# A change to a kernel

A Trainium2 kernel in Tile. Each change is traced through the code before it is run; then its result is given, and at the end why.

## The inputs

From the reference program:

~~~python
D_MODEL = 1024
BATCH = 1
SEQ = 256
DEPTH = 2
GRID_W = 64
CTX_LEN = 256
MLA_HEADS = 8
MLA_NOPE = 64
MLA_ROPE = 32
MLA_QK = MLA_NOPE + MLA_ROPE
MLA_V = 64
Q_LORA = 256
KV_LORA = 128
GQA_HEADS = 8
GQA_KV_HEADS = 2
GQA_GROUP = GQA_HEADS // GQA_KV_HEADS
GQA_HD = 64
N_EXPERTS = 16
N_GROUPS = 4
EXPERTS_PER_GROUP = N_EXPERTS // N_GROUPS
TOP_K = 2
FF_EXPERT = 512
FF_SHARED = 512
ROPE_THETA = 10000.0
EPS = 1e-6
Q_BLOCK = 128
IN_SIZES = (Q_LORA, KV_LORA, MLA_ROPE, GQA_HEADS * GQA_HD, GQA_KV_HEADS * GQA_HD, GQA_KV_HEADS * GQA_HD, 2 * D_MODEL)
IN_COLS = Q_LORA + KV_LORA + MLA_ROPE + GQA_HEADS * GQA_HD + 2 * GQA_KV_HEADS * GQA_HD + 2 * D_MODEL
kernel_name = 'hybrid_mla_gqa_grouped_moe_dit_block'
_drawn_inputs = setup_inputs
def setup_inputs(seed: int = 0) -> dict:
    key = jax.random.key(seed)
    ks = jax.random.split(key, 32)
    f32 = jnp.float32
    def nrm(k, shape, fan_in, mult=1.0):
        return jax.random.normal(k, shape, f32) * (mult * fan_in ** -0.5)
    def gain(k, shape):
        return 1.0 + 0.02 * jax.random.normal(k, shape, f32)
    L = DEPTH
    return {
        'x': jax.random.normal(ks[0], (BATCH, SEQ, D_MODEL), f32),
        'c': jax.random.normal(ks[1], (BATCH, D_MODEL), f32),
        'ctx': jax.random.normal(ks[2], (BATCH, CTX_LEN, D_MODEL), f32),
        'c_ctx': jax.random.normal(ks[3], (D_MODEL,), f32),
        'w_mod': nrm(ks[4], (L, D_MODEL, 6 * D_MODEL), D_MODEL, 0.5),
        'b_mod': 0.02 * jax.random.normal(ks[5], (L, 6 * D_MODEL), f32),
        'g_attn': gain(ks[6], (L, D_MODEL)),
        'g_ffn': gain(ks[7], (L, D_MODEL)),
        'w_in': nrm(ks[8], (L, D_MODEL, IN_COLS), D_MODEL),
        'g_cq': gain(ks[9], (L, Q_LORA)),
        'w_uq': nrm(ks[10], (L, Q_LORA, MLA_HEADS * MLA_QK), Q_LORA),
        'g_ckv': gain(ks[11], (L, KV_LORA)),
        'w_ukv': nrm(ks[12], (L, KV_LORA, MLA_HEADS * (MLA_NOPE + MLA_V)), KV_LORA),
        'g_qa': gain(ks[13], (L, MLA_QK)),
        'g_ka': gain(ks[14], (L, MLA_QK)),
        'g_qb': gain(ks[15], (L, GQA_HD)),
        'g_kb': gain(ks[16], (L, GQA_HD)),
        'w_oa': nrm(ks[17], (L, MLA_HEADS * MLA_V, D_MODEL), MLA_HEADS * MLA_V),
        'w_ob': nrm(ks[18], (L, GQA_HEADS * GQA_HD, D_MODEL), GQA_HEADS * GQA_HD),
        'w_out': nrm(ks[19], (L, D_MODEL, D_MODEL), D_MODEL),
        'w_router': nrm(ks[20], (D_MODEL, N_EXPERTS), D_MODEL),
        'b_router': 0.01 * jax.random.normal(ks[21], (N_EXPERTS,), f32),
        'w_e_gate': nrm(ks[22], (L, N_EXPERTS, D_MODEL, FF_EXPERT), D_MODEL),
        'w_e_up': nrm(ks[23], (L, N_EXPERTS, D_MODEL, FF_EXPERT), D_MODEL),
        'w_e_down': nrm(ks[24], (L, N_EXPERTS, FF_EXPERT, D_MODEL), FF_EXPERT),
        'w_s_gate': nrm(ks[25], (L, D_MODEL, FF_SHARED), D_MODEL),
        'w_s_up': nrm(ks[26], (L, D_MODEL, FF_SHARED), D_MODEL),
        'w_s_down': nrm(ks[27], (L, FF_SHARED, D_MODEL), FF_SHARED),
    }
def setup_inputs(seed=0):
    import zlib
    import numpy as np
    out = dict(_drawn_inputs(seed))
    spreads = {}
    factors = {'g_attn': 8.0,
     'g_cq': 8.0,
     'g_ckv': 8.0,
     'g_qa': 8.0,
     'g_ka': 8.0,
     'g_qb': 8.0,
     'g_kb': 8.0}
    for name, (base, spread) in spreads.items():
        noise = np.random.default_rng([zlib.crc32(name.encode()), seed]).standard_normal(out[name].shape)
        drawn = base * np.exp(spread * noise) if base else spread * noise
        out[name] = jnp.asarray(drawn.astype(out[name].dtype))
    for name, factor in factors.items():
        out[name] = (out[name] * factor).astype(out[name].dtype)
    return out
~~~

## The kernel

This version passes the check below. Parts that the changes do not touch are left out, as marked.

~~~python
import math
from contextlib import ExitStack
import numpy as np
import concourse.bass as bass
import concourse.tile as tile
from concourse import mybir
from concourse.masks import make_identity
F32 = mybir.dt.float32
F32R = mybir.dt.float32r
I32 = mybir.dt.int32
AF = mybir.ActivationFunctionType
ALU = mybir.AluOpType
AX = mybir.AxisListType
PSUM = bass.MemoryType.PSUM
P = 128
D = 1024
KC = D // P
SEQ = 256
CTXN = 256
DEPTH = 2
GRID_W = 64
NH = 8
NOPE = 64
ROPE = 32
QK = NOPE + ROPE
HD = 64
KVL = 128
NE = 16
NG = 4
EPG = NE // NG
FF = 512
EPS = 1e-6
SCALE_A = QK ** -0.5
SCALE_B = HD ** -0.5
SLOTS = (128, 64)
AHEAD = 3
NOROW = 4096
CH = 2048
class Stream:
    def __init__(self, tc, raw, parts=(), size=CH):
        self.nc, self.size = tc.nc, size
        self.rp = [p for p, n in raw for _ in range(n)]
        self.sp = [p for p, n in parts for _ in range(n)]
        self.nr = self.ns = 0
    def raw(self, src, kc, n):
        v = self.rp[self.nr % len(self.rp)].tile([P, CH], F32, tag="raw", name="raw")[:, :kc * n]
        self.nr += 1
        v = v.rearrange("p (k n) -> p k n", k=kc)
        self.nc.sync.dma_start(out=v, in_=src.rearrange("(k p) n -> p k n", p=P))
        return v
    def parts(self, n):
        hp, lp = self.sp[self.ns % len(self.sp)]
        self.ns += 1
        return (hp.tile([P, self.size], F32R, tag="hi", name="hi")[:, :n],
                lp.tile([P, self.size], F32R, tag="lo", name="lo")[:, :n])
    def load(self, src, kc, n):
        nc = self.nc
        v = self.raw(src, kc, n)
        st = min(kc, self.size // n)
        out = []
        for k0 in range(0, kc, st):
            h, lo = (a.rearrange("p (k n) -> p k n", k=st) for a in self.parts(st * n))
            nc.scalar.copy(out=h, in_=v[:, k0:k0 + st])
            nc.vector.tensor_tensor(out=lo, in0=v[:, k0:k0 + st], in1=h.bitcast(F32), op=ALU.subtract)
            out += [(h[:, k], lo[:, k]) for k in range(st)]
        return out
def build(tc, I, out, dbg=None):
    nc = tc.nc
    es = ExitStack()
    def pool(st, name, bufs=1, **kw):
        if kw.get("space") is None:
            kw["reuse_waits"] = "tile"
        return st.enter_context(tc.tile_pool(name=name, bufs=bufs, **kw))
# ... lines 74 to 80 left out
    TT = nc.vector.tensor_tensor
    TS = nc.vector.tensor_scalar
    GT = nc.gpsimd.tensor_tensor
    ACT = nc.scalar.activation
    def mm_bank(name="mm"):
        turn[0] = (turn[0] + 1) % 5
        return (ps if turn[0] in (1, 3) else pq).tile([P, 512], F32, tag="mm", name=name)
    def m2_bank(name="mm"):
        return ps.tile([P, 512], F32, tag="mm", name=name)
    def sc_bank(name="sc"):
        return pq.tile([P, 512], F32, tag="mm", name=name)
    def tr_bank(name="tr"):
        return pt.tile([P, 512], F32, tag="tr", name=name)
    def f(ap):
        return ap.bitcast(F32)
    def ct(shape, name, dt=F32):
        return cp.tile([P] + list(shape), dt, name=name)
# ... lines 98 to 113 left out
    iota_r = ct([P], "iota_r")
    nc.gpsimd.iota(iota_r, pattern=[[1, P]], base=0, channel_multiplier=0, allow_small_or_imprecise_dtypes=True)
# ... lines 116 to 123 left out
    xs = pool(es, "xs", side="right").tile([P, 4, D], F32, name="xs")
# ... lines 125 to 129 left out
    rows = ip.tile([P, P], F32, name="rows")
# ... lines 131 to 142 left out
    for l in range(DEPTH):
        ACT(cs32[:, l, :, 2 * l:2 * l + 2], cols[:, 0:16].rearrange("p (s k) -> p k s", s=2), AF.Silu)
    def gcol(l, k0, n):
        return cols[:, k0 + l * n:k0 + (l + 1) * n]
    TL = (512, 256)
    frows = [dp.tile([TL[l], D], F32, name=f"frows{l}") for l in range(DEPTH)]
    yrows = [dp.tile([2 * TL[l], D], F32, name=f"yrows{l}") for l in range(DEPTH)]
    NBLK = [TL[l] // SLOTS[l] for l in range(DEPTH)]
    tabd = [dp.tile([NBLK[l] - 1, NE * SLOTS[l] // P, P, 3], I32, name=f"tabd{l}") for l in range(DEPTH)]
    sgd = [dp.tile([16, P, TL[l]], F32, name=f"sgd{l}") for l in range(DEPTH)]
    sp = pool(es, "small", 2)
    rawp = (pool(es, "raw", 4), 4)
    def part_pools(st, name, n):
        return ((pool(st, "hi" + name, n), pool(st, "lo" + name, n)), n)
    xst = {}
    def mm3(o, ah, al, bh, bl, start, stop):
        nc.tensor.matmul(o, ah, bh, start=start, stop=False)
        nc.tensor.matmul(o, ah, bl, start=False, stop=False)
        nc.tensor.matmul(o, al, bh, start=False, stop=stop)
    def split(h, lo, src):
        nc.scalar.copy(out=h, in_=src)
        TT(out=lo, in0=src, in1=f(h), op=ALU.subtract)
    def rstd_of(dst, ss, n):
        TS(out=dst, in0=ss, scalar1=1.0 / n, scalar2=EPS, op0=ALU.mult, op1=ALU.add)
        GT(out=dst, in0=dst, in1=neghalf[:, :ss.shape[-1]], op=ALU.pow)
# ... lines 168 to 179 left out
    mrow = [dp.tile([4, 2, D], F32, name=f"mrow{l}") for l in range(DEPTH)]
    def put_row(l, v, src, ss):
        for s in ss:
            nc.gpsimd.dma_start(out=mrow[l][v, s].rearrange("(j f) -> j f", j=4),
                                in_=src.rearrange("(j r) f -> j r f", j=4)[:, 2 * l + s])
    def get_row(dst, l, v, s):
        nc.sync.dma_start(out=dst, in_=mrow[l][v, s:s + 1].to_broadcast([P, D]))
    def mod_piece(stm, l, i):
        box = []
        def step(k2):
            if k2 == 0:
                box.append(pm.tile([P, 256], F32, tag="md", name="md"))
                if i >= 2:
                    b = sp.tile([P, 256], F32, tag="mb", name="mb", bufs=1)
                    box.append(b)
                    nc.gpsimd.memset(b, 0.0)
                    for s in range(2):
                        nc.sync.dma_start(out=b.rearrange("(j r) f -> j r f", j=4)[:, 2 * l + s],
                                          in_=I["b_mod"][l].rearrange("(i j f) -> i j f", i=6, j=4)[i])
            w = stm.raw(I["w_mod"][l][2 * k2 * P:2 * (k2 + 1) * P, D * i:D * (i + 1)], 2, D)
            for kk in range(2):
                k = 2 * k2 + kk
                for j in range(4):
                    nc.tensor.matmul(box[0][32 * j:32 * j + 32, :], cs32[:, l, k, :], w[:, kk, 256 * j:256 * j + 256],
                                     start=k == 0, stop=k == KC - 1, tile_position=(0, 32 * j))
            if k2 == KC // 2 - 1:
                dst = modsb[:, i] if i < 2 else box[1]
                TT(out=dst, in0=box[0], in1=dst, op=ALU.add)
                if i == 4:
                    a2 = sp.tile([P, 256], F32, tag="a2", name="a2", bufs=1)
                    nc.vector.scalar_tensor_tensor(out=a2, in0=dst, scalar=1.0, in1=gfr,
                                                   op0=ALU.add, op1=ALU.mult)
                if i >= 2:
                    put_row(l, {2: 0, 4: 1, 3: 2, 5: 3}[i], a2 if i == 4 else dst, (0,) if l == DEPTH - 1 else (0, 1))
        return [lambda k2=k2: step(k2) for k2 in range(KC // 2)]
    def mod_cols(l):
        A = ct([2, KC], f"modA{l}")
        B = ct([2, KC], f"modB{l}")
        g = gcol(l, 16, 8).rearrange("p (j c) -> p j c", j=4)
        tb = tr_bank()
        for i in range(2):
            for c in range(2):
                o = (2 * i + c) * P
                nc.tensor.transpose(tb[:, o:o + P], modsb[:, i, P * c:P * c + P], ident)
        v = tb.rearrange("p (i c j q) -> p i j c q", i=2, c=2, j=4)
        for s in range(2):
            nc.vector.tensor_copy(B[:, s].rearrange("p (j c) -> p j c", j=4), v[:, 0, :, :, 2 * l + s])
            nc.vector.scalar_tensor_tensor(out=A[:, s].rearrange("p (j c) -> p j c", j=4), in0=v[:, 1, :, :, 2 * l + s],
                                           scalar=1.0, in1=g, op0=ALU.add, op1=ALU.mult)
        modA[l], modB[l] = A, B
    def stream_of(t):
        return 1 if t < 2 else 0
    def layer(l):
        last = l == DEPTH - 1
        NTQ = 2 if last else 4
        Q0 = 4 - NTQ
        T = NTQ * P
        qc = Q0 * P
        strs = (0,) if last else (0, 1)
        les = ExitStack()
        low = pool(les, f"low{l}")
        gq = low.tile([P, 2 * QK + 2 * HD], F32, name=f"gq{l}")
        for nm, o, n in (("g_qa", 0, QK), ("g_ka", QK, QK), ("g_qb", 2 * QK, HD), ("g_kb", 2 * QK + HD, HD)):
            nc.gpsimd.dma_start(out=gq[:, o:o + n], in_=I[nm][l:l + 1].to_broadcast([P, n]))
        gqa, gka = gq[:, 0:QK], gq[:, QK:2 * QK]
        gqb, gkb = gq[:, 2 * QK:2 * QK + HD], gq[:, 2 * QK + HD:]
        hc_es = ExitStack()
        hc = pool(hc_es, f"hc{l}")
        def h_tile(name, shape=(512,), dt=F32):
            n = int(np.prod(shape))
            t = hc.tile([P, 512], dt, tag="H", name=name, bufs=20)[:, :n]
            if len(shape) == 1:
                return t
            names = "abcd"[:len(shape)]
            return t.rearrange(f"p ({' '.join(names)}) -> p {' '.join(names)}", **dict(zip(names, shape)))
        def c_tile(name, dt=F32):
            return hc.tile([P, 512], dt, tag="C", name=name, bufs=6)
        def hs(shape, name):
            return hc.tile([P] + list(shape), F32, name=f"{name}{l}")
# ... lines 259 to 261 left out
        if l == 0:
            i_es.close()
            for i in (0, 1):
                for st in mod_piece(stA, 0, i):
                    st()
        ss = hs([4, 2], "ss")
        r = hs([4], "r")
        hh = sA.tile([P, KC, 512], F32R, name="hh")
        hl = sA.tile([P, KC, 512], F32R, name="hl")
        xn = {}
        for t in range(4):
            for c in range(2):
                ACT(c_tile("jk"), xs[:, t, 512 * c:512 * c + 512], AF.Square, accum_out=ss[:, t, c:c + 1])
            TT(out=ss[:, t, 0:1], in0=ss[:, t, 0:1], in1=ss[:, t, 1:2], op=ALU.add)
            rstd_of(r[:, t:t + 1], ss[:, t, 0:1], D)
            for c in range(2):
                xn[t, c] = h_tile(f"xn{t}{c}")
                TS(out=xn[t, c], in0=xs[:, t, 512 * c:512 * c + 512], scalar1=r[:, t:t + 1], scalar2=None, op0=ALU.mult)
        mod_cols(l)
        for t in range(4):
            s_ = stream_of(t)
            for c in range(2):
                tb = tr_bank()
                for k in range(4):
                    nc.tensor.transpose(tb[:, k * P:(k + 1) * P], xn[t, c][:, k * P:(k + 1) * P], ident)
                hr = c_tile("hr")
                for k in range(4):
                    kk = 4 * c + k
                    A_, B_ = modA[l][:, s_, kk:kk + 1], modB[l][:, s_, kk:kk + 1]
                    if k % 2 == 0:
                        ACT(hr[:, k * P:(k + 1) * P], tb[:, k * P:(k + 1) * P], AF.Identity, bias=B_, scale=A_)
                    else:
                        TS(out=hr[:, k * P:(k + 1) * P], in0=tb[:, k * P:(k + 1) * P], scalar1=A_, scalar2=B_,
                           op0=ALU.mult, op1=ALU.add)
                split(hh[:, 4 * c:4 * c + 4, t * P:(t + 1) * P], hl[:, 4 * c:4 * c + 4, t * P:(t + 1) * P],
                      hr.rearrange("p (k q) -> p k q", k=4))
        def proj(c0, n, tiles, evac):
            ws = [w for k0 in (0, 4) for w in stA.load(I["w_in"][l][k0 * P:(k0 + 4) * P, c0:c0 + n], 4, n)]
            for t in tiles:
                pb = mm_bank()
                for k in range(KC):
                    mm3(pb[:, :n], hh[:, k, t * P:(t + 1) * P], hl[:, k, t * P:(t + 1) * P],
                        *ws[k], k == 0, k == KC - 1)
                evac(t, pb[:, :n])
# ... lines 306 to 311 left out
        def headnorm(src, dst):
            a, d = src.shape[1:]
            sq = hc.tile([P, 512], F32, tag="sq", name="sq", bufs=1)[:, :a * d].rearrange("p (a d) -> p a d", a=a)
            GT(out=sq, in0=src, in1=src, op=ALU.mult)
            nc.vector.tensor_reduce(out=dst, in_=sq, axis=AX.X, op=ALU.add)
        def rope_apply(x, tabc, tabs):
            nh, w = x.shape[1:]
            hw = w // 4
            m = hc.tile([P, 512], F32, tag="rp", name="rp", bufs=1)[:, :nh * w].rearrange("p (h w) -> p h w", h=nh)
            m2 = hc.tile([P, 512], F32, tag="rp2", name="rp2", bufs=1)[:, :nh * w].rearrange("p (h w) -> p h w", h=nh)
            GT(out=m, in0=x, in1=tabc.unsqueeze(1).to_broadcast([P, nh, w]), op=ALU.mult)
            for a in range(2):
                for b in range(2):
                    d0 = a * 2 * hw + b * hw
                    s0 = a * 2 * hw + (1 - b) * hw
                    TT(out=m2[:, :, d0:d0 + hw], in0=x[:, :, s0:s0 + hw],
                       in1=tabs[:, d0:d0 + hw].unsqueeze(1).to_broadcast([P, nh, hw]), op=ALU.mult)
            TT(out=x, in0=m, in1=m2, op=ALU.add)
        def fold(g, off, w, name):
            hw = w // 4
            c = hs([2, w], name + "c")
            s = hs([2, w], name + "s")
            GT(out=c, in0=rope[:, :, off:off + w], in1=g.unsqueeze(1).to_broadcast([P, 2, w]), op=ALU.mult)
            for a in range(2):
                for b in range(2):
                    d0 = a * 2 * hw + b * hw
                    s0 = a * 2 * hw + (1 - b) * hw
                    GT(out=s[:, :, d0:d0 + hw], in0=rope[:, :, off + w + d0:off + w + d0 + hw],
                       in1=g[:, s0:s0 + hw].unsqueeze(1).to_broadcast([P, 2, hw]), op=ALU.mult)
            return c, s
# ... lines 342 to 347 left out
        TT(out=gkk[:, :NOPE], in0=gka[:, :NOPE], in1=gqa[:, :NOPE], op=ALU.mult)
        def flat(ap):
            return ap.rearrange("p a b -> p (a b)")
        def ev1(t, pb):
            nc.scalar.copy(out=tok1[t][:, 0:384], in_=pb[:, 0:384])
            nc.vector.tensor_copy(kr[:, t], pb[:, 384:416])
            jk = c_tile("jk")
            ACT(jk[:, :256], pb[:, 0:256], AF.Square, accum_out=ss1[:, t:t + 1])
            ACT(jk[:, 256:384], pb[:, 256:384], AF.Square, accum_out=ss1[:, 4 + t:5 + t])
        gssk, grk = hs([4, 2], "gssk"), hs([4, 2], "grk")
        gssq, grq, gnq = hs([4, 8], "gssq"), hs([4, 8], "grq"), hs([4, 8], "gnq")
        def ev3(t, pb):
            i, u = divmod(t, 2)
            nc.scalar.copy(out=kvb[i][:, u], in_=pb)
            headnorm(kvb[i][:, u, 0:128].rearrange("p (h d) -> p h d", h=2), gssk[:, t])
        def k_prep():
# ... lines 364 to 372 left out
            for g in range(2):
                tb = tr_bank()
                for t in range(4):
                    kd = hc.tile([P, 2, HD], F32, tag="kd", name="kd", bufs=2)
                    nc.gpsimd.tensor_copy(kd, kvb[t // 2][:, t % 2, g * HD:(g + 1) * HD].unsqueeze(1)
                                          .to_broadcast([P, 2, HD]))
                    nc.tensor.transpose(tb[:, t * P:(t + 1) * P], flat(kd), ident)
                kh = h_tile(f"gkh{g}", dt=F32R)
                kl = h_tile(f"gkl{g}", dt=F32R)
                split(kh, kl, tb)
                kts.append((kh, kl))
            return kts
        def ev2(t, pb):
            qb[t] = h_tile(f"qb{t}", (8, HD))
            nc.scalar.copy(out=qb[t], in_=pb.rearrange("p (h d) -> p h d", h=8))
            headnorm(qb[t], gssq[:, t])
            rstd_of(grq[:, t], gssq[:, t], HD)
            TS(out=gnq[:, t], in0=grq[:, t], scalar1=-SCALE_B, scalar2=None, op0=ALU.mult)
            TS(out=grq[:, t], in0=grq[:, t], scalar1=SCALE_B, scalar2=None, op0=ALU.mult)
            if t < 2:
                GT(out=qb[t], in0=qb[t], in1=gqb.unsqueeze(1).to_broadcast([P, 8, HD]), op=ALU.mult)
            else:
                rope_apply(qb[t], tqb[0][:, t - 2], tqb[1][:, t - 2])
        proj(0, 416, range(4), ev1)
        TS(out=ss1[:, 0:4], in0=ss1[:, 0:4], scalar1=0.5, scalar2=None, op0=ALU.mult)
        rstd_of(r1, ss1, KVL)
        cT, cTl = [], []
        for j in range(3):
            tb = tr_bank()
            for t in range(4):
                nc.tensor.transpose(tb[:, t * P:(t + 1) * P], tok1[t][:, j * P:(j + 1) * P], ident)
            cT.append(c_tile(f"cT{j}", F32R))
            cTl.append(c_tile(f"cTl{j}", F32R))
            split(cT[j], cTl[j], tb)
        proj(928, 256, range(4), ev3)
        kts = k_prep()
        proj(416, 512, range(Q0, 4), ev2)
        def wgain(src, kc, n, g, name):
            v = stA.raw(src, kc, n)
            h, lo = (a.rearrange("p (k n) -> p k n", k=kc) for a in wtiles(name, kc * n))
            for k in range(kc):
                ACT(h[:, k], v[:, k], AF.Copy, scale=g[:, k:k + 1])
                nc.vector.scalar_tensor_tensor(out=lo[:, k], in0=v[:, k], scalar=g[:, k:k + 1], in1=f(h[:, k]),
                                               op0=ALU.mult, op1=ALU.subtract)
            return h, lo
        def mla_prep(q):
# ... lines 419 to 421 left out
            ssk = sp.tile([P, 2, 4], F32, tag="ssk", name="ssk")
            ssq = sp.tile([P, 2, 4], F32, tag="ssq", name="ssq")
            rk = sp.tile([P, 2, 4], F32, tag="rk", name="rk")
            rq = sp.tile([P, 2, 4], F32, tag="rq", name="rq")
            nq = sp.tile([P, 2, 4], F32, tag="nq", name="nq")
# ... lines 427 to 469 left out
        def wtiles(name, n):
            return stA.parts(n)
        quarter = {q: mla_prep(q) for q in range(2)}
        for i4 in range(4):
            c0 = 1184 + i4 * 512
            ws = [w for k0 in (0, 4) for w in stA.load(I["w_in"][l][k0 * P:(k0 + 4) * P, c0:c0 + 512], 4, 512)]
            for j in range(4):
# ... lines 477 to 481 left out
                g = sA.tile([P, T], F32, tag="gst", name="gst", bufs=2)
# ... lines 483 to 487 left out
        oh = [op.tile([P, T], F32R, name=f"oh{i}") for i in range(8)]
        ol = [op.tile([P, T], F32R, name=f"ol{i}") for i in range(8)]
# ... lines 490 to 492 left out
        def wtiles(name, n):
            return [bp.tile([P, n], F32R, tag=name + c, name=name + c, bufs=1) for c in "hl"]
        def tiny(name, n=1):
            return sp.tile([P, n], F32, tag=name, name=name, bufs=4)
        def evac(i, o, src):
            (nc.scalar.copy if i % 2 == 0 else nc.vector.tensor_copy)(out=o, in_=src)
        def mla_pair(qa, ka, vv, rq, nq):
            kt, qt = [], []
            for h in range(2):
                for dst, src, t0, tag in ((kt, ka, 0, "kt"), (qt, qa, Q0, "qt")):
# ... lines 503 to 506 left out
                    dst.append(bp.tile([P, 512], F32, tag=tag, name=tag, bufs=4))
                    evac(h + len(qt), dst[h][:QK, :n], tb[:QK, :n])
            def qmm(j, pb, t, nkeys):
                c = (t - Q0) * P
                nc.tensor.matmul(pb, qt[j][:QK, c:c + P], kt[j][:QK, :nkeys], start=True, stop=True)
            def sel(a):
                a = a.rearrange("p i (u h) -> p (i u) h", u=2)
                return lambda j, t, n: a[:, t:t + n, j]
            return qmm, sel(rq), sel(nq), lambda j, t: vv[:, t, j]
        def gqa_pair(p_):
# ... lines 517 to 521 left out
            for j, (a, b) in enumerate(((0, 64), (64, 0))):
                q = bp.tile([P, 512], F32R, tag="qt", name="qs", bufs=4)
# ... lines 524 to 527 left out
            def qmm(j, pb, t, nkeys):
                c = (t - Q0) * P
                nc.tensor.matmul(pb, qs[j][:, c:c + P], kh[:, :nkeys], start=True, stop=False)
                nc.tensor.matmul(pb, qs[j][:, c:c + P], kl[:, :nkeys], start=False, stop=True)
            def sel(a):
                return lambda j, t, n: a[:, t:t + n, 2 * p_ + j]
            return (qmm, sel(grq), sel(gnq),
                    lambda j, t: kvb[t // 2][:, t % 2, 128 + 64 * g:192 + 64 * g])
        def probs(pair, t, n, nkeys):
            qmm, sc, nsc, vst = pair
            out_ = []
            for j in range(2):
# ... lines 540 to 546 left out
                pr = bp.tile([P, n, nkeys], F32, tag="pr", name="pr", bufs=8)
# ... lines 548 to 553 left out
        def values(pair, t, n, nkeys, prs, d):
# ... lines 555 to 557 left out
            for j in range(2):
# ... lines 559 to 563 left out
                pts.append(bp.tile([P, 512], F32, tag="pt", name="pt", bufs=4))
# ... lines 565 to 605 left out
        yhl = [[yp.tile([P, T], F32R, name=f"y{p_}{i}") for i in range(8)] for p_ in "hl"]
        gt1 = {s: yp.tile([P, D], F32, name=f"gt1{s}") for s in strs}
# ... lines 608 to 611 left out
        yh, yl = yhl
        for cg in range(2):
            wo = [stC.load(I[nm][l][:, cg * 512:(cg + 1) * 512], 4, 512) for nm in ("w_oa", "w_ob")]
            for j in range(4):
                i = cg * 4 + j
                sg = []
                for br in range(2):
                    s = mp.tile([P, T], F32, tag="sg", name="sg", bufs=4)
# ... lines 620 to 634 left out
        def bcast(name, v, s, p_):
            t = p_.tile([P, D], F32, name=f"{name}{s}")
            get_row(t, l, v, s)
            return t
        A2 = {s: bcast("A2", 1, s, ab) for s in strs}
        B2 = {s: bcast("B2", 2, s, ab) for s in strs}
        for blk in range(2):
            ws = [w for k0 in (0, 4) for w in stC.load(I["w_out"][l][k0 * P:(k0 + 4) * P, blk * 512:(blk + 1) * 512], 4, 512)]
            for t in range(Q0, 4):
# ... lines 644 to 647 left out
                tmp = yp.tile([P, 512], F32, tag="rtmp", name="rtmp", bufs=2)
# ... lines 649 to 655 left out
        NT = NTQ
# ... lines 657 to 661 left out
        fl = fT.tile([P, KC, T], F32R, name=f"fl{l}")
        fh = fT.tile([P, KC, T], F32R, name=f"fh{l}")
        def small(shape, name, dt=F32):
            return rt.tile([P] + list(shape), dt, name=name)
# ... lines 666 to 669 left out
        with ExitStack() as x_es:
            xp = pool(x_es, f"fx{l}", side="right")
            ss = xp.tile([P, 4], F32, name="ss")
            r = xp.tile([P, 4], F32, name="r")
            for t in range(NT):
                s_ = stream_of(t + Q0)
                fr = xp.tile([P, D], F32, name=f"fr{t}")
# ... lines 677 to 693 left out
        sh = shp.tile([P, 4, T], F32R, name="shh")
        sl = shp.tile([P, 4, T], F32R, name="shl")
        gt2 = fp_.tile([P, len(strs), D], F32, name="gt2")
        for s in strs:
            get_row(gt2[:, s], l, 3, s)
        pb = mm_bank("router")
# ... lines 700 to 712 left out
        TT(out=sel, in0=sc, in1=brt.unsqueeze(1).to_broadcast([P, NT, NE]), op=ALU.add)
# ... lines 714 to 716 left out
        TT(out=mxp, in0=g4[:, :, 0:2], in1=g4[:, :, 2:4], op=ALU.max)
        TT(out=mnp, in0=g4[:, :, 0:2], in1=g4[:, :, 2:4], op=ALU.min)
        top = small([NT * NG, 1], "top")
        snd = small([NT * NG, 1], "snd")
        TT(out=top, in0=mxp[:, :, 0:1], in1=mxp[:, :, 1:2], op=ALU.max)
        TT(out=snd, in0=mxp[:, :, 0:1], in1=mxp[:, :, 1:2], op=ALU.min)
        TT(out=mnp[:, :, 0:1], in0=mnp[:, :, 0:1], in1=mnp[:, :, 1:2], op=ALU.max)
        TT(out=snd, in0=snd, in1=mnp[:, :, 0:1], op=ALU.max)
        gsc = small([NT, NG], "gsc")
        TT(out=gsc.rearrange("p t (g o) -> p (t g) o", o=1), in0=top, in1=snd, op=ALU.add)
        def first_max(src, n, name):
            mx = small([NT], name + "m")
            oh_ = small([NT, n], name + "o")
            ix = small([NT], name + "i")
            nc.vector.tensor_reduce(out=mx, in_=src, axis=AX.X, op=ALU.max)
            TT(out=oh_, in0=src, in1=mx.unsqueeze(2).to_broadcast([P, NT, n]), op=ALU.is_equal)
            TS(out=oh_, in0=oh_, scalar1=-100.0, scalar2=100.0, op0=ALU.mult, op1=ALU.add)
            TT(out=oh_, in0=oh_, in1=iota_e[:, :n].unsqueeze(1).to_broadcast([P, NT, n]), op=ALU.add)
            nc.vector.tensor_reduce(out=ix, in_=oh_, axis=AX.X, op=ALU.min)
            TT(out=oh_, in0=oh_, in1=ix.unsqueeze(2).to_broadcast([P, NT, n]), op=ALU.is_equal)
            return oh_
        gm = first_max(gsc, NG, "fg")
        TS(out=gm, in0=gm, scalar1=1e30, scalar2=-1e30, op0=ALU.mult, op1=ALU.add)
        msk = small([NT, NE], "msk")
        TT(out=msk.rearrange("p t (g e) -> p (t g) e", g=NG), in0=g4,
           in1=gm.rearrange("p t g -> p (t g)").unsqueeze(2).to_broadcast([P, NT * NG, EPG]), op=ALU.add)
        A = [first_max(msk, NE, "f1")]
        m2 = small([NT, NE], "m2")
        TS(out=m2, in0=A[0], scalar1=-2e30, scalar2=None, op0=ALU.mult)
        TT(out=m2, in0=m2, in1=msk, op=ALU.add)
        A.append(first_max(m2, NE, "f2"))
        M = small([NT + 1, NE], "M")
        TT(out=M[:, :NT], in0=A[0], in1=A[1], op=ALU.add)
# ... lines 750 to 754 left out
        pb = mm_bank("pos")[:, :(NT + 1) * NE]
# ... lines 756 to 761 left out
        for r_ in range(2):
# ... lines 763 to 765 left out
        TT(out=ws_, in0=wgt[:, 0], in1=wgt[:, 1], op=ALU.add)
        nc.vector.reciprocal(ws_, ws_)
        TT(out=wgt, in0=wgt, in1=ws_.unsqueeze(1).to_broadcast([P, 2, NT]), op=ALU.mult)
        cnt = small([1], "cnt")
        nc.vector.tensor_reduce(out=cnt, in_=pos[:, NT], axis=AX.X, op=ALU.max)
        cnti = fp_.tile([P, 1], I32, name="cnti")
        nc.vector.tensor_copy(cnti, cnt)
        C = SLOTS[l]
        G = P // C
        NR = NE // G
        slot = fp_.tile([P, 2, NT], F32, name="slot")
        odd = fp_.tile([P, 2, NT], F32, name="odd")
        mov = fp_.tile([P, 2, NT, NR, 3], F32, name="mov")
        pay = small([2, NT, 3], "pay")
        for r_ in range(2):
# ... lines 781 to 785 left out
        for r_ in range(2):
# ... lines 787 to 795 left out
            TT(out=mov[:, r_], in0=hot.unsqueeze(3).to_broadcast([P, NT, NR, 3]),
               in1=pay[:, r_].unsqueeze(2).to_broadcast([P, NT, NR, 3]), op=ALU.mult)
        def table(blk, tp):
            col = tp.tile([P, 2, NT], F32, tag="col", name="col")
            TS(out=col, in0=slot, scalar1=float(-C * blk), scalar2=None, op0=ALU.add)
            if G == 2:
                for op_, x in ((ALU.is_ge, float(C)), (ALU.is_lt, 0.0)):
                    if op_ == ALU.is_ge or blk:
                        bad = tp.tile([P, 2, NT], F32, tag="bad", name="bad")
                        TS(out=bad, in0=col, scalar1=x, scalar2=1024.0, op0=op_, op1=ALU.mult)
                        TT(out=col, in0=col, in1=bad, op=ALU.add)
                TT(out=col, in0=col, in1=odd, op=ALU.add)
            pb = mm_bank("tab")[:, :NR * 3]
            ohs = []
            for i in range(2 * NT):
                r_, t = divmod(i, NT)
                ohs.append(tp.tile([P, P], F32, tag="oh", name="oh", bufs=2 * NT))
                TS(out=ohs[i], in0=iota_r, scalar1=col[:, r_, t:t + 1], scalar2=None, op0=ALU.is_equal)
            for i in range(2 * NT):
                r_, t = divmod(i, NT)
                nc.tensor.matmul(pb, ohs[i], mov[:, r_, t].rearrange("p r c -> p (r c)"), start=i == 0, stop=i == 2 * NT - 1)
            tb_ = tp.tile([P, NR, 3], I32, tag="tab", name="tab")
            v = pb.rearrange("p (r c) -> p r c", c=3)
            for c in (0, 2):
                rows_ = tp.tile([P, NR], F32, tag="rows", name="rows")
                TS(out=rows_, in0=v[:, :, c], scalar1=float(NOROW), scalar2=None, op0=ALU.add)
                nc.vector.tensor_copy(tb_[:, :, c], rows_)
            nc.vector.tensor_copy(f(tb_)[:, :, 1], v[:, :, 1])
            return tb_
        tabp = pool(mes, f"tab{l}", 2, side="right")
        for _ in range(2):
            nc.gpsimd.memset(tabp.tile([P, D], F32, tag="xg", name="xg"), 0.0)
        tab = table(0, tabp)
        with ExitStack() as x_es:
            xp = pool(x_es, f"shx{l}")
            sil = [xp.tile([P, T], F32, name=f"sil{j}") for j in range(4)]
            for wi, nm in enumerate(("w_s_gate", "w_s_up")):
                ws = [w for k0 in (0, 4) for w in stD.load(I[nm][l][k0 * P:(k0 + 4) * P, :], 4, 512)]
                for j in range(4):
                    pb = mm_bank()
                    for k in range(KC):
                        wh, wl = ws[k]
# ... lines 838 to 846 left out
        ep = pool(e_es, f"exp{l}", 2)
        stE = Stream(tc, [rawp] + raw2, [wpool] + ([] if last else [part_pools(e_es, f"E{l}", 2)]), CH // 2)
        yprev = []
        if G == 2:
            pad = [ep.tile([P, 4, P], F32R, name=f"pad{c}", bufs=1) for c in "hl"]
            for p_ in pad:
                nc.gpsimd.memset(f(p_), 0.0)
        def shared_down(blk):
            ws = stE.load(I["w_s_down"][l][:, blk * 512:(blk + 1) * 512], 4, 512)
            for t in range(NT):
                pb = m2_bank()
                for k in range(4):
                    mm3(pb, sh[:, k, t * P:(t + 1) * P], sl[:, k, t * P:(t + 1) * P], *ws[k], k == 0, k == 3)
                tm = ep.tile([P, 512], F32, tag="hs", name="tm")
                TT(out=tm, in0=pb, in1=gt2[:, stream_of(t + Q0), blk * 512:(blk + 1) * 512], op=ALU.mult)
                xv = xs[:, t + Q0, blk * 512:(blk + 1) * 512]
                GT(out=xv, in0=xv, in1=tm, op=ALU.add)
        def gather(idx):
            x_ = tabp.tile([P, D], F32, tag="xg", name="xg")
            nc.gpsimd.indirect_dma_start(out=x_[:, :], out_offset=None, in_=frows[l][:, :],
                                         in_offset=bass.IndirectOffsetOnAxis(ap=idx, axis=0),
                                         bounds_check=T - 1, oob_is_err=False)
            xt = ep.tile([P, G, KC, 2, C], F32R, tag="xt", name="xt")
            for half_ in range(2):
                tb = tr_bank()
                for k in range(4):
                    kk = half_ * 4 + k
                    nc.tensor.transpose(tb[:, k * P:(k + 1) * P], x_[:, kk * P:(kk + 1) * P], ident)
                v = tb.rearrange("p (k g s) -> p g k s", k=4, g=G)
                for g in range(G):
                    split(xt[:, g, half_ * 4:half_ * 4 + 4, 0], xt[:, g, half_ * 4:half_ * 4 + 4, 1], v[:, g])
            return xt
        def first(xt, g, src):
            ws = [w for k0 in (0, 4) for w in stE.load(src(k0), 4, 512)]
            pb = sc_bank("pgu")
            for k in range(KC):
                if G == 1:
                    mm3(pb, xt[:, 0, k, 0], xt[:, 0, k, 1], *ws[k], k == 0, k == KC - 1)
                else:
                    x2 = xt[:, g, k].rearrange("p a s -> p (a s)")
                    for i in range(2):
                        nc.tensor.matmul(pb, x2, ws[k][i], start=k == 0 and i == 0, stop=k == KC - 1 and i == 1)
            return pb
        def folded(a, o):
            for k in range(4):
                nc.tensor.matmul(o[:, k * 64:k * 64 + 64], a[:, k * P:(k + 1) * P], foldm, start=True, stop=True)
        def gate_act(pg):
            if G == 1:
                h_ = ep.tile([P, 512], F32, tag="hs", name="hs")
                ACT(h_, pg, AF.Silu)
                return h_
            gs = ep.tile([P, 512], F32, tag="hs", name="gs")
            nc.scalar.copy(out=gs, in_=pg)
            tb = tr_bank("ht")
            folded(gs, tb)
            h_ = ep.tile([P, 256], F32, tag="hf", name="hf")
            ACT(h_, tb[:, 0:256], AF.Silu)
            return h_
        def middle(h_, pu, gate_, g=0):
            tb = pm.tile([P, 512], F32, tag="md", name="ht")
            if g == 0:
                hth = ep.tile([P, 4, C], F32R, tag="hth", name="hth")
                htl = ep.tile([P, 4, C], F32R, tag="htl", name="htl")
            else:
                hth, htl = pad
            if G == 1:
                nc.vector.scalar_tensor_tensor(out=h_, in0=pu, scalar=gate_, in1=h_, op0=ALU.mult, op1=ALU.mult)
                for k in range(4):
                    nc.tensor.transpose(tb[:, k * P:(k + 1) * P], h_[:, k * P:(k + 1) * P], ident)
                split(hth, htl, tb.rearrange("p (k s) -> p k s", k=4))
                return hth, htl
            us = ep.tile([P, 512], F32, tag="us", name="us")
            nc.vector.tensor_copy(us, pu)
            folded(us, tb)
            TT(out=h_, in0=h_, in1=tb[:, 0:256], op=ALU.mult)
            split(hth[:, :, g * C:], htl[:, :, g * C:], h_.rearrange("p (k s) -> p k s", k=4))
            return hth, htl
        def second(h, g, src, yo, gate_):
            a, b_ = g * C, g * C + C
            for b in range(2):
                ws = stE.load(src(b), 4, 512)
                pb = m2_bank()
                for k in range(4):
                    wh, wl = ws[k]
                    for i, (x, w) in enumerate(((h[0], wh), (h[0], wl), (h[1], wh))):
                        nc.tensor.matmul(pb[:b_], x[:, k], w, start=k == 0 and i == 0, stop=k == 3 and i == 2)
                o = yo[a:b_, b * 512:(b + 1) * 512]
                if G == 1:
                    nc.scalar.copy(out=o, in_=pb)
                else:
                    ACT(o, pb[a:b_], AF.Copy, scale=gate_[a:b_])
        def scatter(yo, dest):
            i_ = nc.gpsimd.indirect_dma_start(
                out=yrows[l][:, :], out_offset=bass.IndirectOffsetOnAxis(ap=dest, axis=0),
                in_=yo[:, :], in_offset=None, bounds_check=2 * T - 1, oob_is_err=False)
            for p_ in yprev:
                tc.declare_no_dep(i_.ins, p_.ins, reason="every row has one writer")
            yprev.append(i_)
        def yo_tile():
            return ep.tile([P, D], F32, tag="yo", name="yo")
        def src_of(e):
            return [lambda k0: I["w_e_gate"][l, e][k0 * P:(k0 + 4) * P, :],
                    lambda k0: I["w_e_up"][l, e][k0 * P:(k0 + 4) * P, :],
                    lambda b: I["w_e_down"][l, e][:, b * 512:(b + 1) * 512]]
        if last:
            shared_down(0)
            shared_down(1)
        X = gather(tab[:, 0, 0:1])
        hg = gate_act(first(X, 0, src_of(0)[0]))
        for e in range(NE):
            r_, g = divmod(e, G)
            pu = first(X, g, src_of(e)[1])
            if g == G - 1 and e + 1 < NE:
                X = gather(tab[:, r_ + 1, 0:1])
            if g == 0:
                yo = yo_tile()
            gate_ = f(tab)[:, r_, 1:2]
            h = middle(hg, pu, gate_, g)
            if e + 1 < NE:
                hg = gate_act(first(X, (e + 1) % G, src_of(e + 1)[0]))
            second(h, g, src_of(e)[2], yo, gate_)
            if g == G - 1:
                scatter(yo, tab[:, r_, 2:3])
            if not last and e in (6, 8):
                shared_down((e - 6) // 2)
        cv = nc.values_load(cnti[0:1, 0:1], min_val=0, max_val=T)
        with tc.If(cv > C):
            nb = NBLK[l] - 1
            for b in range(nb):
                nc.sync.dma_start(out=tabd[l][b].rearrange("r p c -> p r c"), in_=table(b + 1, tabp))
            with tc.For_i(0, NR, 1) as e:
                tv = tabd[l].rearrange("b r p c -> r b p c")
                tb2 = ep.tile([P, nb, 3], I32, tag="tb2", name="tb2", bufs=1)
                for b in range(nb):
                    nc.sync.dma_start(out=tb2[:, b], in_=tv[bass.ds(e, 1), b].rearrange("o p c -> (o p) c"))
                def dyn(nm, g):
                    return I[nm][l].rearrange("(r g) k n -> g r k n", g=G)[g][bass.ds(e, 1)]
                one = lambda ap: ap.rearrange("o k n -> (o k) n")
                for b in range(nb):
                    yprev.clear()
                    X = gather(tb2[:, b, 0:1])
                    yo = yo_tile()
                    gate_ = f(tb2)[:, b, 1:2]
                    for g in range(G):
                        hg = gate_act(first(X, g, lambda k0: one(dyn("w_e_gate", g)[:, k0 * P:(k0 + 4) * P, :])))
                        pu = first(X, g, lambda k0: one(dyn("w_e_up", g)[:, k0 * P:(k0 + 4) * P, :]))
                        second(middle(hg, pu, gate_, g), g,
                               lambda b_: one(dyn("w_e_down", g)[:, :, b_ * 512:(b_ + 1) * 512]), yo, gate_)
                    scatter(yo, tb2[:, b, 2:3])
        xt2 = [ep.tile([P, 2, D], F32, tag="xt", name="y1") for _ in range(NT // 2)]
        for t in range(NT):
            y0 = (ep, tabp)[t // 2].tile([P, D], F32, tag=("yo", "xg")[t // 2], name="y0")
            y1 = xt2[t // 2][:, t % 2]
            nc.sync.dma_start(out=y0, in_=yrows[l][t * P:(t + 1) * P])
            nc.sync.dma_start(out=y1, in_=yrows[l][T + t * P:T + (t + 1) * P])
            GT(out=y0[:, 0:512], in0=y0[:, 0:512], in1=y1[:, 0:512], op=ALU.add)
            TT(out=y0[:, 512:], in0=y0[:, 512:], in1=y1[:, 512:], op=ALU.add)
            TT(out=y0, in0=y0, in1=gt2[:, stream_of(t + Q0)], op=ALU.mult)
            xv = xs[:, t + Q0]
            TT(out=xv, in0=xv, in1=y0, op=ALU.add)
            if last:
                nc.sync.dma_start(out=out[0][t * P:(t + 1) * P], in_=xv)
        e_es.close()
        w_es.close()
        mes.close()
        if dbg is not None and dbg[0] == f"xm{l}":
            for t in range(Q0, 4):
                nc.sync.dma_start(out=dbg[1][(t - Q0) * P:(t - Q0 + 1) * P, :], in_=xs[:, t])
    for l in range(DEPTH):
        layer(l)
        if dbg is not None and dbg[0][-1] == str(l):
            break
    es.close()
def rope_table():
    def ang(pos, half):
        inv = np.float32(10000.0) ** (-np.arange(0, half, 2, dtype=np.float32) / np.float32(half))
        return pos.astype(np.float32)[:, None] * inv[None, :].astype(np.float32)
    tok = np.arange(SEQ)
    row, col = tok // GRID_W, tok % GRID_W
# ... lines 1026 to 1032 left out
_INS = ['x', 'c', 'ctx', 'c_ctx', 'w_mod', 'b_mod', 'g_attn', 'g_ffn', 'w_in', 'g_cq', 'w_uq', 'g_ckv', 'w_ukv',
        'g_qa', 'g_ka', 'g_qb', 'g_kb', 'w_oa', 'w_ob', 'w_out', 'w_router', 'b_router',
        'w_e_gate', 'w_e_up', 'w_e_down', 'w_s_gate', 'w_s_up', 'w_s_down']
def kernel(**inputs):
# ... lines 1037 to 1039 left out
    arrays, I = {}, {}
    for name in _INS + ["rope_tab"]:
        a = rope_table() if name == "rope_tab" else np.ascontiguousarray(inputs[name])
        arrays[f"in_{name}_dram"] = a
        I[name] = nc.dram_tensor(f"in_{name}_dram", a.shape, mybir.dt.from_np(a.dtype), kind="ExternalInput").ap()
    out = nc.dram_tensor("out_0_dram", (1, SEQ, D), F32, kind="ExternalOutput").ap()
# ... lines 1046 to 1050 left out
~~~

## The check

Each version is built for the chip and then run in the instruction-level simulator with its race detector on. The run must end, and the outputs must be finite and agree with the reference within bounds. A version can fail by a data race, a semaphore race, a deadlock, NaN or inf, wrong values, a read of memory that it has not written, or a refusal by the build. The simulator fills memory that was never written with NaN and refuses most reads of bytes that still belong to an earlier tile. Tile gives a tile its slot at its first write; tiles of one tag take their slots in the order in which the code first writes them, while other ready work may be reordered; a deadlock over slots is found when the kernel is built. The race detector takes semaphore waits and drains, with what follows from them, as order. Queue order serves between TensorE's matmuls and transposes, except in the row-tile case below; on another engine it does not order a compute instruction's write after an earlier compute instruction's read, whatever the distance. It also counts as data races, when nothing orders them, two engines on one PSUM bank and 32-partition quadrant, reads included; two matmuls from different row tiles of one tiling mode into one bank and quadrant; and two Pool instructions in which different Q7 cores both read or both write the same 16 partitions, the cores being counted from each operand's start partition. A wait on an engine's compute instruction covers its earlier compute instructions. Most reads of SBUF or PSUM bytes last written under another tensor's name are refused, padding included.

## Change 1, to the kernel above

~~~diff
--- before.py
+++ after.py
@@ -34,6 +34,7 @@
 SCALE_B = HD ** -0.5
 SLOTS = (128, 64)
 AHEAD = 3
+FB_AT = 4
 NOROW = 4096
 CH = 2048
 class Stream:
@@ -229,6 +230,12 @@
         modA[l], modB[l] = A, B
     def stream_of(t):
         return 1 if t < 2 else 0
+    rst = ct([4, 2], "rst")
+    def row_stat(t, jk):
+        for c in range(2):
+            ACT(jk, xs[:, t, 512 * c:512 * c + 512], AF.Square, accum_out=rst[:, t, c:c + 1])
+        TT(out=rst[:, t, 0:1], in0=rst[:, t, 0:1], in1=rst[:, t, 1:2], op=ALU.add)
+        rstd_of(rst[:, t, 0:1], rst[:, t, 0:1], D)
     def layer(l):
         last = l == DEPTH - 1
         NTQ = 2 if last else 4
@@ -261,22 +268,19 @@
         stA = Stream(tc, [rawp], [part_pools(a_es, f"A{l}", 5)], CH // 2)
         if l == 0:
             i_es.close()
+            for t in range(4):
+                row_stat(t, c_tile("jk"))
             for i in (0, 1):
                 for st in mod_piece(stA, 0, i):
                     st()
-        ss = hs([4, 2], "ss")
-        r = hs([4], "r")
         hh = sA.tile([P, KC, 512], F32R, name="hh")
         hl = sA.tile([P, KC, 512], F32R, name="hl")
         xn = {}
         for t in range(4):
             for c in range(2):
-                ACT(c_tile("jk"), xs[:, t, 512 * c:512 * c + 512], AF.Square, accum_out=ss[:, t, c:c + 1])
-            TT(out=ss[:, t, 0:1], in0=ss[:, t, 0:1], in1=ss[:, t, 1:2], op=ALU.add)
-            rstd_of(r[:, t:t + 1], ss[:, t, 0:1], D)
-            for c in range(2):
                 xn[t, c] = h_tile(f"xn{t}{c}")
-                TS(out=xn[t, c], in0=xs[:, t, 512 * c:512 * c + 512], scalar1=r[:, t:t + 1], scalar2=None, op0=ALU.mult)
+                TS(out=xn[t, c], in0=xs[:, t, 512 * c:512 * c + 512], scalar1=rst[:, t, 0:1], scalar2=None,
+                   op0=ALU.mult)
         mod_cols(l)
         for t in range(4):
             s_ = stream_of(t)
@@ -394,6 +398,14 @@
             else:
                 rope_apply(qb[t], tqb[0][:, t - 2], tqb[1][:, t - 2])
         proj(0, 416, range(4), ev1)
+        if l == 0:
+            z = h_tile("zero")
+            nc.gpsimd.memset(z, 0.0)
+            for l2 in range(DEPTH):
+                n = 2 * TL[l2] // P
+                for c in range(2):
+                    nc.gpsimd.dma_start(out=yrows[l2].rearrange("(n p) d -> p n d", p=P)[:, :, 512 * c:512 * c + 512],
+                                        in_=z.unsqueeze(1).to_broadcast([P, n, 512]))
         TS(out=ss1[:, 0:4], in0=ss1[:, 0:4], scalar1=0.5, scalar2=None, op0=ALU.mult)
         rstd_of(r1, ss1, KVL)
         cT, cTl = [], []
@@ -814,7 +826,7 @@
             for i in range(2 * NT):
                 r_, t = divmod(i, NT)
                 nc.tensor.matmul(pb, ohs[i], mov[:, r_, t].rearrange("p r c -> p (r c)"), start=i == 0, stop=i == 2 * NT - 1)
-            tb_ = tp.tile([P, NR, 3], I32, tag="tab", name="tab")
+            tb_ = tp.tile([P, NR, 3], I32, tag="tab" if blk == 0 else "tab2", name="tab", bufs=1 if blk == 0 else 2)
             v = pb.rearrange("p (r c) -> p r c", c=3)
             for c in (0, 2):
                 rows_ = tp.tile([P, NR], F32, tag="rows", name="rows")
@@ -951,61 +963,82 @@
         if last:
             shared_down(0)
             shared_down(1)
-        X = gather(tab[:, 0, 0:1])
-        hg = gate_act(first(X, 0, src_of(0)[0]))
+        def fallback():
+            cv = nc.values_load(cnti[0:1, 0:1], min_val=0, max_val=T)
+            with tc.If(cv > C):
+                nb = NBLK[l] - 1
+                for b in range(nb):
+                    nc.sync.dma_start(out=tabd[l][b].rearrange("r p c -> p r c"), in_=table(b + 1, tabp))
+                with tc.For_i(0, NR, 1) as e:
+                    tv = tabd[l].rearrange("b r p c -> r b p c")
+                    tb2 = ep.tile([P, nb, 3], I32, tag="tb2", name="tb2", bufs=1)
+                    for b in range(nb):
+                        nc.sync.dma_start(out=tb2[:, b], in_=tv[bass.ds(e, 1), b].rearrange("o p c -> (o p) c"))
+                    def dyn(nm, g):
+                        return I[nm][l].rearrange("(r g) k n -> g r k n", g=G)[g][bass.ds(e, 1)]
+                    one = lambda ap: ap.rearrange("o k n -> (o k) n")
+                    for b in range(nb):
+                        yprev.clear()
+                        X = gather(tb2[:, b, 0:1])
+                        yo = yo_tile()
+                        gate_ = f(tb2)[:, b, 1:2]
+                        for g in range(G):
+                            hg = gate_act(first(X, g, lambda k0: one(dyn("w_e_gate", g)[:, k0 * P:(k0 + 4) * P, :])))
+                            pu = first(X, g, lambda k0: one(dyn("w_e_up", g)[:, k0 * P:(k0 + 4) * P, :]))
+                            second(middle(hg, pu, gate_, g), g,
+                                   lambda b_: one(dyn("w_e_down", g)[:, :, b_ * 512:(b_ + 1) * 512]), yo, gate_)
+                        scatter(yo, tb2[:, b, 2:3])
         for e in range(NE):
             r_, g = divmod(e, G)
+            if e == FB_AT:
+                fallback()
+            if e in (0, FB_AT):
+                X = gather(tab[:, r_, 0:1])
+                hg = gate_act(first(X, g, src_of(e)[0]))
             pu = first(X, g, src_of(e)[1])
-            if g == G - 1 and e + 1 < NE:
+            if g == G - 1 and e + 1 not in (FB_AT, NE):
                 X = gather(tab[:, r_ + 1, 0:1])
             if g == 0:
                 yo = yo_tile()
             gate_ = f(tab)[:, r_, 1:2]
             h = middle(hg, pu, gate_, g)
-            if e + 1 < NE:
+            if e + 1 not in (FB_AT, NE):
                 hg = gate_act(first(X, (e + 1) % G, src_of(e + 1)[0]))
             second(h, g, src_of(e)[2], yo, gate_)
-            if g == G - 1:
+            if g == G - 1 and r_ < NR - 1:
                 scatter(yo, tab[:, r_, 2:3])
             if not last and e in (6, 8):
                 shared_down((e - 6) // 2)
-        cv = nc.values_load(cnti[0:1, 0:1], min_val=0, max_val=T)
-        with tc.If(cv > C):
-            nb = NBLK[l] - 1
-            for b in range(nb):
-                nc.sync.dma_start(out=tabd[l][b].rearrange("r p c -> p r c"), in_=table(b + 1, tabp))
-            with tc.For_i(0, NR, 1) as e:
-                tv = tabd[l].rearrange("b r p c -> r b p c")
-                tb2 = ep.tile([P, nb, 3], I32, tag="tb2", name="tb2", bufs=1)
-                for b in range(nb):
-                    nc.sync.dma_start(out=tb2[:, b], in_=tv[bass.ds(e, 1), b].rearrange("o p c -> (o p) c"))
-                def dyn(nm, g):
-                    return I[nm][l].rearrange("(r g) k n -> g r k n", g=G)[g][bass.ds(e, 1)]
-                one = lambda ap: ap.rearrange("o k n -> (o k) n")
-                for b in range(nb):
-                    yprev.clear()
-                    X = gather(tb2[:, b, 0:1])
-                    yo = yo_tile()
-                    gate_ = f(tb2)[:, b, 1:2]
-                    for g in range(G):
-                        hg = gate_act(first(X, g, lambda k0: one(dyn("w_e_gate", g)[:, k0 * P:(k0 + 4) * P, :])))
-                        pu = first(X, g, lambda k0: one(dyn("w_e_up", g)[:, k0 * P:(k0 + 4) * P, :]))
-                        second(middle(hg, pu, gate_, g), g,
-                               lambda b_: one(dyn("w_e_down", g)[:, :, b_ * 512:(b_ + 1) * 512]), yo, gate_)
-                    scatter(yo, tb2[:, b, 2:3])
+        rowf = ep.tile([P, NT], F32, tag="rowf", name="rowf", bufs=1)
+        for t in range(NT):
+            TS(out=rowf[:, t:t + 1], in0=tab[:, NR - 1, 0:1], scalar1=float(-t * P), scalar2=None, op0=ALU.add)
         xt2 = [ep.tile([P, 2, D], F32, tag="xt", name="y1") for _ in range(NT // 2)]
         for t in range(NT):
-            y0 = (ep, tabp)[t // 2].tile([P, D], F32, tag=("yo", "xg")[t // 2], name="y0")
+            y0 = (tabp, ep)[t // 2].tile([P, D], F32, tag=("xg", "yc")[t // 2], name="y0")
             y1 = xt2[t // 2][:, t % 2]
-            nc.sync.dma_start(out=y0, in_=yrows[l][t * P:(t + 1) * P])
-            nc.sync.dma_start(out=y1, in_=yrows[l][T + t * P:T + (t + 1) * P])
-            GT(out=y0[:, 0:512], in0=y0[:, 0:512], in1=y1[:, 0:512], op=ALU.add)
-            TT(out=y0[:, 512:], in0=y0[:, 512:], in1=y1[:, 512:], op=ALU.add)
-            TT(out=y0, in0=y0, in1=gt2[:, stream_of(t + Q0)], op=ALU.mult)
+            nc.scalar.dma_start(out=y0, in_=yrows[l][t * P:(t + 1) * P])
+            nc.scalar.dma_start(out=y1, in_=yrows[l][T + t * P:T + (t + 1) * P])
+            gt = gt2[:, stream_of(t + Q0)]
             xv = xs[:, t + Q0]
+            for eng, a, b in ((GT, 0, 512), (TT, 512, D)):
+                eng(out=y0[:, a:b], in0=y0[:, a:b], in1=y1[:, a:b], op=ALU.add)
+                eng(out=y0[:, a:b], in0=y0[:, a:b], in1=gt[:, a:b], op=ALU.mult)
             TT(out=xv, in0=xv, in1=y0, op=ALU.add)
+        for t in range(NT):
+            gt = gt2[:, stream_of(t + Q0)]
+            xv = xs[:, t + Q0]
+            oh_ = tabp.tile([P, P], F32, tag="oh", name="oh", bufs=2 * NT)
+            TS(out=oh_, in0=iota_r, scalar1=rowf[:, t:t + 1], scalar2=None, op0=ALU.is_equal)
+            for c in range(2):
+                pb = mm_bank("yl")
+                nc.tensor.matmul(pb, oh_, yo[:, 512 * c:512 * c + 512], start=True, stop=True)
+                tm = ep.tile([P, 512], F32, tag="hs", name="tm")
+                TT(out=tm, in0=pb, in1=gt[:, 512 * c:512 * c + 512], op=ALU.mult)
+                (GT, TT)[c](out=xv[:, 512 * c:512 * c + 512], in0=xv[:, 512 * c:512 * c + 512], in1=tm, op=ALU.add)
             if last:
                 nc.sync.dma_start(out=out[0][t * P:(t + 1) * P], in_=xv)
+            else:
+                row_stat(t, tm)
         e_es.close()
         w_es.close()
         mes.close()
~~~

### Trace

1. The hunks, in order.
- `FB_AT = 4`: new constant.
- `rst` [P,4,2] in `cp`; `row_stat` writes a junk tile, `rst`, and reads `xs`.
- Layer head: `row_stat` with tag "C" junk for l=0; `ss`, `r` removed; `xn` reads `rst`.
- l=0: tile `z` (tag "H") zeroed; four GpSimd DMAs zero both `yrows`.
- `table`: tag "tab" gets 1 slot, later blocks use "tab2" with 2.
- Expert loop: `fallback()` moves to e=4; the last round is not scattered; `rowf` added; `y0` tags become "xg" and "yc"; loads move to ScalarE's queue; a one-hot matmul adds the last `yo`; `row_stat(t, tm)` for layer 1.

2. `rst`. Is it written before `xn` reads it? For l=0 the four `row_stat` calls come first. For l=1 they run at the end of layer 0, where NT=4 and Q0=0, so `xs[:, t]` is the tile just updated in `xv`. `rstd_of` works in place on `rst[:, t, 0:1]`: TS on VectorE, then GT pow, both tracked on one tile. Both ACTs write the same `jk` from ScalarE; at the layer end `tm` was read by `(GT, TT)[1]`, which is VectorE, and the ACT write follows that read through Tile's dependency. Each junk tile has no reader, so tag "C" frees. Lines left out may use `ss` or `r`; the later `ss` and `r` in `xp` are defined afresh.

3. Zero fill. n = 8 for layer 0 and 4 for layer 1. The destination [128, n, 512] names each element once, in 2 KiB runs. The Trainium skill, "DMA: Bandwidth & Descriptors", allows a source that repeats, and partition dim 128 is outermost. The `memset` precedes the DMAs on tile `z`. Tag "H" has 20 slots; `z` holds one until its DMAs end, and these depend only on the memset, so no cycle forms.

4. Fallback at e=4, slots. Layer 0 (G=1, NR=16): at e=3, `e + 1 not in (FB_AT, NE)` is false, so no `X` or `hg` is prefetched. `yo` of e=3 is scattered before the `If`. Layer 1 (G=2, NR=8): e=3 has r_=1, g=1, scatter done; e=4 has r_=2, g=0, and `gather(tab[:, 2, 0:1])` starts afresh. No "xt", "hs", "yo" or PSUM tile stays live across the block. `tab` stays live, which is why `table(b + 1)` moves to "tab2"; with the old shared tag and nb=3 a third tile would still rotate, now it never competes. `pad` columns 0:64 stay zero, since `middle` writes `g * C:` only.

5. Scatter order. `scatter` declares no dependency on each entry of `yprev`. In the block `yprev.clear()` runs per b, so each fallback scatter keeps its dependency on earlier ones. After tracing, `yprev` holds the last fallback scatter. The scatter of e=4 drops its edge to that one and keeps edges to those of e=0..3. Does it race the fallback scatter? Block-0 rows and overflow rows differ, as each (token, choice) has one slot, and empty slots carry `NOROW` and are skipped by `bounds_check`. Tile schedules an `If` as a unit. The edges to the zero fill are never dropped: those DMAs are not in `yprev`.

6. Last round, layer 0. Expert 15 is left in `yo`. Its rows in `yrows` stay zero from step 3, unless they overflowed, in which case the fallback wrote them. `tab[:, 15, 0]` is the gather index into `frows`, that is the token number in 0..511, or 4096 for an empty slot. `rowf[:, t]` = index − 128t. For t=0, token 5 gives 5; for t=3, token 400 gives 16; an empty slot gives at least 3712 and matches nothing in `iota_r`. `oh_[p, j]` is slot by token, and `matmul(pb, oh_, yo...)` contracts over slots into token rows. The gate is already in `yo` through `middle`. An int32 input on VectorE converts exactly below 2^24, per the Trainium skill, "VectorE: DVE Perf Modes".

7. Last round, layer 1. Round 7 holds experts 14 (rows 0:64) and 15 (rows 64:128), both written by `second` with the gate scale. A token choosing both gets two ones in its column, and the matmul sums them, which equals y0+y1 of the old code. The multiply by `gt` distributes over the sum.

8. Do empty slots now bring NaN? Before, garbage rows of `yo` were dropped by the scatter; now 0 × NaN would spread. `yo` row p derives from `x_` row p, and skipped gather rows keep the slot's earlier bytes. The "xg" slots were zeroed by the `memset` line, run twice, then hold finite `frows` data. The `y0` writes to "xg" come only after the last gather. In the G=2 path the `folded` matmuls contract over all slots already. Values are finite, and the empty-slot gate comes from a matmul with a zero one-hot, so it is 0.

9. Slots at the tail. `yo` stays live until the final matmuls, so `y0` leaves tag "yo". Layer 0: t=0,1 take both "xg" slots after the last gather's transposes; t=2,3 take "yc" with 2 slots. `xt2` takes both "xt" slots once `X` of e=14 and 15 release. Layer 1 uses only "xg". `oh_` reuses tag "oh" with the same `bufs=2 * NT`; earlier tiles are dead. `tm` on "hs" rotates after `h_` releases.

10. PSUM and engines. `pb` is written by one matmul and read only by VectorE, with one PSUM input. GT touches `xv`, `tm`, `y0`, `y1`, `gt` in SBUF only, all from partition 0. The two GT ops on `y0[:, 0:512]` are a tracked read-after-write, with each core on its own partitions. An fp32 matmul with N=512 fills one bank. The loads on `nc.scalar` read `yrows` after all scatters through tracked edges; same-dtype copies are legal there.

11. Space. In layer 0 `ep` gains "yc", 2 × 4 KiB = 8 KiB per partition, plus small `rowf`; `tabp` gains "tab2". Pool sizes for `raw2`, `wpool`, `fT` and others sit in left-out lines, so the total cannot be formed. This is an open risk of refusal.

12. Weighing. No printed line leads to a certain failure. The riskiest new access is the load of `yrows` rows that no scatter writes, closed by `nc.gpsimd.dma_start(out=yrows[l2]...` in the zero fill, followed by the scatter of e=4 beside the fallback, closed by disjoint rows. The 8 KiB growth and the `If` in mid-pipeline remain possible build refusals. The forecast is a pass.

Verdict before the run: it passes the check (chance of passing: 62 in 100).

### Result

The version passed the check.

## Why change 1 passed

A near version deadlocked:

~~~text
DeadlockException: Deadlock detected!
Tile mb_10623 (needed by I-10624, InstMemset from kernel.py::196) is waiting for a slot of tag 'mb' (without tag= or offset=, a tile's tag is its name) of pool 'small' (bufs=1); all of that tag's slots are held by mb_10228.
Tile tab_5058 (needed by I-5030, BassTileConditionalBlock from kernel.py::968) is waiting for a slot of tag 'tab' (without tag= or offset=, a tile's tag is its name) of pool 'tab0' (bufs=2); only 1 of that tag's slots is held (by tab_4667), but this control-flow block can't start until as many are free as its body uses.
[cut]
~~~

From that version to this one:

~~~diff
--- before.py
+++ after.py
@@ -35,5 +35,5 @@
 SLOTS = (128, 64)
 AHEAD = 3
-FB_AT = 0
+FB_AT = 4
 NOROW = 4096
 CH = 2048
@@ -827,5 +827,5 @@
                 r_, t = divmod(i, NT)
                 nc.tensor.matmul(pb, ohs[i], mov[:, r_, t].rearrange("p r c -> p (r c)"), start=i == 0, stop=i == 2 * NT - 1)
-            tb_ = tp.tile([P, NR, 3], I32, tag="tab", name="tab")
+            tb_ = tp.tile([P, NR, 3], I32, tag="tab" if blk == 0 else "tab2", name="tab", bufs=1 if blk == 0 else 2)
             v = pb.rearrange("p (r c) -> p r c", c=3)
             for c in (0, 2):
@@ -989,12 +989,13 @@
                                    lambda b_: one(dyn("w_e_down", g)[:, :, b_ * 512:(b_ + 1) * 512]), yo, gate_)
                         scatter(yo, tb2[:, b, 2:3])
-        X = gather(tab[:, 0, 0:1])
-        hg = gate_act(first(X, 0, src_of(0)[0]))
         for e in range(NE):
+            r_, g = divmod(e, G)
             if e == FB_AT:
                 fallback()
-            r_, g = divmod(e, G)
+            if e in (0, FB_AT):
+                X = gather(tab[:, r_, 0:1])
+                hg = gate_act(first(X, g, src_of(e)[0]))
             pu = first(X, g, src_of(e)[1])
-            if g == G - 1 and e + 1 < NE:
+            if g == G - 1 and e + 1 not in (FB_AT, NE):
                 X = gather(tab[:, r_ + 1, 0:1])
             if g == 0:
@@ -1002,5 +1003,5 @@
             gate_ = f(tab)[:, r_, 1:2]
             h = middle(hg, pu, gate_, g)
-            if e + 1 < NE:
+            if e + 1 not in (FB_AT, NE):
                 hg = gate_act(first(X, (e + 1) % G, src_of(e + 1)[0]))
             second(h, g, src_of(e)[2], yo, gate_)
~~~

The most fragile place was the move of `fallback()` into the expert loop. Its `tc.If` block now runs while `tab`, the result of `table(0, tabp)`, still has readers ahead. The rule comes from the near version's message: a control-flow block cannot start until as many slots of a tag are free as its body uses. There the body's `table(b + 1, tabp)` tiles shared tag "tab" of pool 'tab0' (bufs=2). `tab_4667`, likely the block-0 table, held one slot until the gathers and scatters after the block, so I-5030 never started. In the kernel before the change the block stood after the loop, where `tab` had no reader left.

The line `tag="tab" if blk == 0 else "tab2"` gives the body two slots of its own. The conditions `e + 1 not in (FB_AT, NE)` and `if e in (0, FB_AT)` keep `X` ("xt") and `hg` from staying live across the block. The near version did hold them; the cut message does not show those tags, and the tag change alone was not run. The 'mb' wait is likely a consequence.

The rows of `yrows` that the unscattered last round leaves unwritten are covered by the zero fill; its values are added by the one-hot matmul. The pass settles nothing about the chip.

The trace in hindsight. Step 4 decided it: nothing is prefetched across the block, and `table(b + 1)` leaves tag "tab". One clause there is false: "with the old shared tag and nb=3 a third tile would still rotate". The near run shows that the shared tag deadlocks, with 1 of 2 slots held by `tab_4667` and the block unable to start. Step 12 then ranked the `yrows` load as riskiest, above this slot risk. Steps 6 and 8 rested on left-out lines for `pay` and `foldm`; step 2 left uses of `ss` and `r` to them. The result settles step 11's 8 KiB doubt and the mid-loop `If`: both build.

To carry over. When a `tc.If` block moves earlier in a Tile kernel, list every tile still read after it and check whether the block's body allocates from the same tag; as the near version's message puts it, such a block can't start until as many of that tag's slots are free as its body uses.
